# A change to a kernel

A Trainium2 kernel in raw Bass. Each change is traced through the code before it is run; then its result is given, and at the end why.

## The inputs

From the reference program:

~~~python
D_MODEL = 2048
BATCH = 1
SEQ = 256
DEPTH = 2
MEM_LEN = 256
N_MIXERS = 2
HEAD_DIM = 128
MIX_WIDTH = D_MODEL
CROSS_HEADS = 4
CROSS_WIDTH = CROSS_HEADS * HEAD_DIM
TOK_WIDTH = MIX_WIDTH - CROSS_WIDTH
CONV_WIDTH = 3
DIFF_HEAD_DIM = 64
DIFF_HEADS = TOK_WIDTH // (2 * DIFF_HEAD_DIM)
IN_WIDTH = 3 * TOK_WIDTH + CROSS_WIDTH + MIX_WIDTH
ROPE_THETA = 10000.0
RMS_EPS = 1e-6
Q_BLOCK = 128
NEG_BIG = -1e30
N_CONV_LAYERS = (DEPTH + 1) // 2
N_DIFF_LAYERS = DEPTH // 2
kernel_name = "hybrid_shortconv_diffattn_memxattn"
_drawn_inputs = setup_inputs
def setup_inputs(seed: int = 0) -> dict:
    key = jax.random.key(seed)
    ks = jax.random.split(key, 14)
    f32 = jnp.float32
    x = jax.random.normal(ks[0], (BATCH, SEQ, D_MODEL), f32)
    mem = jax.random.normal(ks[1], (BATCH, MEM_LEN, D_MODEL), f32)
    offsets = jax.random.randint(ks[2], (BATCH, 1), 0, 1024, dtype=jnp.int32)
    positions = offsets + jnp.arange(SEQ, dtype=jnp.int32)[None, :]
    pre_norm = 1.0 + 0.05 * jax.random.normal(ks[3], (DEPTH, D_MODEL), f32)
    post_norm = 1.0 + 0.05 * jax.random.normal(ks[4], (DEPTH, D_MODEL), f32)
    mem_norm = 1.0 + 0.05 * jax.random.normal(ks[5], (DEPTH, D_MODEL), f32)
    w_in = jax.random.normal(ks[6], (DEPTH, D_MODEL, IN_WIDTH), f32) * D_MODEL ** -0.5
    w_kv_mem = jax.random.normal(ks[7], (DEPTH, D_MODEL, 2 * CROSS_WIDTH), f32) * D_MODEL ** -0.5
    w_out = jax.random.normal(ks[8], (DEPTH, MIX_WIDTH, D_MODEL), f32) * MIX_WIDTH ** -0.5
    conv_w = jax.random.normal(ks[9], (N_CONV_LAYERS, TOK_WIDTH, CONV_WIDTH), f32) * CONV_WIDTH ** -0.5
    diff_lambda = 0.1 * jax.random.normal(ks[10], (N_DIFF_LAYERS, 4, DIFF_HEAD_DIM), f32)
    diff_subln = 1.0 + 0.05 * jax.random.normal(ks[11], (N_DIFF_LAYERS, 2 * DIFF_HEAD_DIM), f32)
    return {"x": x, "mem": mem, "positions": positions, "pre_norm": pre_norm,
            "post_norm": post_norm, "mem_norm": mem_norm, "w_in": w_in,
            "w_kv_mem": w_kv_mem, "w_out": w_out, "conv_w": conv_w,
            "diff_lambda": diff_lambda, "diff_subln": diff_subln}
def setup_inputs(seed=0):
    import zlib
    import numpy as np
    out = dict(_drawn_inputs(seed))
    spreads = {}
    factors = {'mem_norm': 8.0, 'diff_lambda': 4.473, 'diff_subln': 8.0}
    for name, (base, spread) in spreads.items():
        noise = np.random.default_rng([zlib.crc32(name.encode()), seed]).standard_normal(out[name].shape)
        drawn = base * np.exp(spread * noise) if base else spread * noise
        out[name] = __import__('jax').numpy.asarray(drawn.astype(out[name].dtype))
    for name, factor in factors.items():
        out[name] = (out[name] * factor).astype(out[name].dtype)
    return out
~~~

## The kernel

This version passes the check below. Parts that the changes do not touch are left out, as marked.

~~~python
import math
import numpy as np
import concourse.bass as bass
from concourse import mybir
D_MODEL, SEQ, MEM_LEN, DEPTH = 2048, 256, 256, 2
HEAD_DIM, CROSS_HEADS, DIFF_DIM, CONV_WIDTH = 128, 4, 64, 3
CROSS_WIDTH = CROSS_HEADS * HEAD_DIM
TOK_WIDTH = D_MODEL - CROSS_WIDTH
ROPE_THETA, RMS_EPS, NEG_BIG = 10000.0, 1e-6, -1e30
P = 128
KT = D_MODEL // P
TT = SEQ // P
BCOLS = 256
# ... lines 14 to 16 left out
B_UNITS = KT * BCOLS // UNIT
A_UNITS = KT * ACOLS // UNIT
B_KT = KT // B_UNITS
A_KT = KT // A_UNITS
PAIRS = TOK_WIDTH // BCOLS
# ... lines 22 to 40 left out
G_PAIR, U_PAIR = 43, 208
G_XG1, U_XG1 = 61, 280
# ... lines 43 to 48 left out
class Steps:
    def __init__(self, eng, sem, base=0):
        self.eng, self.sem, self.base, self.n = eng, sem, base, 0
    def did(self, ins):
        ins.then_inc(self.sem, 1)
        self.n += 1
    def need(self):
        if isinstance(self.base, int) and self.base + self.n == 0:
            return
        self.eng.wait_ge(self.sem, self.base + self.n)
def build(nc, x_in, mem_in, positions, pre_norm, post_norm, mem_norm, w_in, w_kv_mem, w_out,
# ... lines 60 to 64 left out
    XA = sb("hT_split", [P, KT, 2 * SEQ], f32r)
# ... lines 66 to 69 left out
    XB = sb("memT_split", [P, KT, 2 * MEM_LEN], f32r)
    L1 = nc.alloc_sbuf_tensor_at("layer1_area", [P, KT * 2 * MEM_LEN], f32, offset=xb_at).ap()
    xres = sb("x_residual", [P, TT, D_MODEL])
# ... lines 73 to 88 left out
    convw = sb("convw", [P, 2 * PAIRS * CONV_WIDTH])
    cols = sb("columns", [P, 96])
    mem_raw = S.rearrange("p (t d) -> p t d", t=TT)
    y_all = S.rearrange("p (t d) -> p t d", t=TT)
    V = S[:, 0:TT * TOK_WIDTH].rearrange("p (t d) -> p t d", t=TT)
    tanh1 = S[:, 3072:3584].rearrange("p (c t) -> p c t", c=2)
    br1 = S[:, 3584:4096].rearrange("p (c t) -> p c t", c=2)
    xprob = [a[:, 0:2048].rearrange("p (h k) -> p h k", h=2 * CROSS_HEADS) for a in (S, L1)]
    xprobT = [a[:, 2048:4096].rearrange("p (h k) -> p h k", h=CROSS_HEADS) for a in (S, L1)]
    crossT1 = L1[:, 7168:8192].rearrange("p (h t) -> p h t", h=CROSS_HEADS)
    def l1(at):
        return L1[:, at:at + 512]
    qT, qrot, kT, krot = l1(0), l1(512), l1(1024), l1(1536)
    sgate = [l1(2048).rearrange("p (c t) -> p c t", c=2), l1(2560).rearrange("p (c t) -> p c t", c=2)]
    prob = L1[:, 3072:4608].rearrange("p (h m k) -> p h m k", h=2, m=2)
    probT = L1[:, 4608:5376].rearrange("p (h k) -> p h k", h=2)
    o_sb = l1(5376).rearrange("p (g e) -> p g e", g=4)
    o_sq = l1(5888).rearrange("p (g e) -> p g e", g=4)
    val1 = l1(6400).rearrange("p (c t) -> p c t", c=2)
    gpost = area[:, 0:D_MODEL]
    xin = area[:, 0:512].rearrange("p (c t) -> p c t", c=2)
    val0 = area[:, 512:1024].rearrange("p (c t) -> p c t", c=2)
    conv = area[:, 1024:1536].rearrange("p (c t) -> p c t", c=2)
    upad = area[:, 1536:2052].rearrange("p (c t) -> p c t", c=2)
    xg_flat = xgate.rearrange("p h t -> p (h t)")
# ... lines 114 to 120 stand in the diff
    mem_rstd, x_rstd, y_rstd = cols[:, 4:6], cols[:, 6:8], cols[:, 8:10]
    lam_dot, lam_exp, neg_lam = cols[:, 10:12], cols[:, 12:14], cols[:, 14:15]
    ss = cols[:, 16:24]
    y_ss = cols[:, 24:32]
    rs_v, rs_t, rs_i = cols[:, 32:36], cols[:, 36:40], cols[:, 40:44]
    xmax, xnegmax, xsum, xrcp = (cols[:, 44 + 8 * i:52 + 8 * i] for i in range(4))
    o_rstd = cols[:, 76:80]
    subg_raw, o_eps = cols[:, 80:81], cols[:, 82:86]
    y_root, y_part, y_half, root_begun = cols[:, 86:88], cols[:, 88:90], cols[:, 90:92], cols[:, 92:93]
    ps = nc.alloc_psum_tensor("psum", [P, 8, 512], f32).ap()
    def banks(s):
        return ps[:, 2 * s:2 * s + 2, :]
    score = ps[:, 4:8, :].rearrange("p (m b) c -> p m b c", b=2)
    score1 = score[:, :, 0, :].rearrange("p m (h k) -> p m h k", h=2)
    score0 = score[:, :, 1, 0:256].rearrange("p m (h k) -> p m h k", h=2)
    def sem(name):
        return nc.alloc_semaphore(name)
    raw_loaded = [sem(f"raw_loaded{i}") for i in range(SLOTS)]
    hi_ready, lo_ready = sem("hi_ready"), sem("lo_ready")
    unit_done, half_done = sem("unit_done"), sem("half_done")
    small_copied = sem("small_copied")
    bank_free = sem("bank_free")
    mem_loaded = [sem(f"mem_loaded{i}") for i in range(4)]
    x_loaded, rows_loaded, misc_loaded = sem("x_loaded"), sem("rows_loaded"), sem("misc_loaded")
    gpost_loaded, rot_loaded, out_stored = sem("gpost_loaded"), sem("rot_loaded"), sem("out_stored")
    late_loaded = sem("positions_lambda_loaded")
    mem_squared, x_squared, x_new = sem("mem_squared"), sem("x_squared"), sem("x_new")
    y_squared, y_taken = sem("y_squared"), sem("y_taken")
    ident_step, const_ready = sem("ident_step"), sem("const_ready")
    tr_done, tr_hi, tr_lo = sem("tr_done"), sem("tr_hi"), sem("tr_lo")
    mem_kept, mem1_hi, mem1_lo = sem("mem_kept"), sem("mem1_hi"), sem("mem1_lo")
    norm_turned, norm_ready = sem("norm_turned"), sem("norm_ready")
    diag_ready, row_done, row_copied = sem("diag_ready"), sem("row_done"), sem("row_copied")
    xs_ready = sem("xs_ready")
    angle_ready, table_ready = sem("angle_ready"), sem("table_ready")
    km_ready = sem("km_ready")
    xs_done, xmax_ready, xexp_done, xprob_ready = (sem("xscore_done"), sem("xmax_ready"),
                                                   sem("xexp_done"), sem("xprob_ready"))
    xt_done, xpt_ready, xo_done, xo_taken = sem("xturn_done"), sem("xprobT_ready"), sem("xout_done"), sem("xout_taken")
    tanh_done, branch_ready = sem("tanh_done"), sem("branch_ready")
    rope_done, s_done, max_ready, exp_done = sem("rope_done"), sem("score_done"), sem("max_ready"), sem("exp_done")
    w_ready, wt_done, wt_ready = sem("weights_ready"), sem("weights_turned"), sem("weightsT_ready")
    pv_done, o_copied, on_ready, n_done, o_taken = sem("pv_done"), sem("o_copied"), sem("o_normed"), sem("o_turned"), sem("o_taken")
    out_ready = sem("out_ready")
    part_ready, root_ready = sem("y_part_ready"), sem("y_root_ready")
    dve_step = sem("dve_step")
    X_SCALE, D_SCALE = HEAD_DIM ** -0.5, DIFF_DIM ** -0.5
# ... lines 168 to 170 left out
    def _(sp):
        def unit(u, slot, dst, src):
            if not isinstance(u, int) or u >= SLOTS:
                sp.wait_ge(lo_ready, u - SLOTS + 1)
            sp.dma_start(dst, src).then_inc(raw_loaded[slot], 16)
        def column_group(u, w, col, at={}):
            w = w.rearrange("(k p) n -> p k n", p=P)
            for n in range(B_UNITS):
                if n in at:
                    at[n]()
                unit(u + n, n % SLOTS, raw[:, n % SLOTS, :].rearrange("p (k c) -> p k c", k=B_KT),
                     w[:, B_KT * n:B_KT * (n + 1), bass.ds(col, BCOLS)])
# ... lines 183 to 189 left out
        def load_mem(i):
            sp.dma_start(mem_raw[:, :, 512 * i:512 * (i + 1)], mem_v[:, :, 512 * i:512 * (i + 1)])\
              .then_inc(mem_loaded[i], 16)
        def load_rest():
            sp.dma_start(xres, x_in[0].rearrange("(t p) d -> p t d", p=P)).then_inc(x_loaded, 16)
            sp.dma_start(cols[:, 0:2], rope_consts).then_inc(misc_loaded, 16)
            sp.dma_start(subg_raw, diff_subln[0].rearrange("(p a) -> p a", a=1)).then_inc(misc_loaded, 16)
            sp.dma_start(convw.rearrange("p (t k) -> p t k", k=CONV_WIDTH),
                         conv_w[0].rearrange("(t p) k -> p t k", p=P)).then_inc(misc_loaded, 16)
        first_loads = {i: lambda i=i: load_mem(i) for i in range(4)}
        other_loads = {1: load_rest}
        def memory(l, u):
            for i in range(2):
                column_group(u + B_UNITS * i, w_kv_mem[l], BCOLS * i, at=first_loads if l + i == 0 else
                             other_loads if l == 0 else {})
            row_group(u + 2 * B_UNITS, w_kv_mem[l], CROSS_WIDTH, in_order)
        memory(0, U_KM0)
        for i in range(2):
            column_group(U_QM0 + B_UNITS * i, w_in[0], QM_COL + BCOLS * i)
        for i in range(2):
            column_group(U_XG0 + B_UNITS * i, w_in[0], XGATE_COL + BCOLS * i)
        with sp.Fori(0, PAIRS) as j:
            for g, col in enumerate((0, 2 * TOK_WIDTH, TOK_WIDTH, GATE_COL)):
                column_group(j * (4 * B_UNITS) + (U_MIX + B_UNITS * g), w_in[0], j * BCOLS + col)
        for g in range(4):
            row_group(U_OUT0 + A_UNITS * g, w_out[0], ACOLS * g, OUT_ORDER)
        memory(1, U_KM1)
        for i in range(2):
            column_group(U_QM1 + B_UNITS * i, w_in[1], QM_COL + BCOLS * i)
        for g in range(3):
            row_group(U_V + A_UNITS * g, w_in[1], 2 * TOK_WIDTH + ACOLS * g, in_order)
        def swap_halves(G, src, dst):
            sp.wait_ge(bank_free, G + 1)
            for b in range(4):
                o = 32 * (b ^ 1)
                sp.dma_start(dst[32 * b:32 * b + 32, :], src[o:o + 32, :]).then_inc(rot_loaded, 16)
        def pair(p, first=False):
            for g, col in enumerate((0, TOK_WIDTH, GATE_COL)):
                column_group(p * (3 * B_UNITS) + (U_PAIR + B_UNITS * g), w_in[1], p * BCOLS + col)
                if g == 0 and not first:
                    swap_halves(p * 3 + (G_PAIR - 2), kT, krot)
            swap_halves(p * 3 + G_PAIR, qT, qrot)
        pair(0, first=True)
        with sp.Fori(1, PAIRS) as p:
            pair(p)
        column_group(U_XG1, w_in[1], XGATE_COL)
        swap_halves(G_PAIR + 3 * PAIRS - 2, kT, krot)
        column_group(U_XG1 + B_UNITS, w_in[1], XGATE_COL + BCOLS)
        for g in range(4):
            row_group(U_OUT1 + A_UNITS * g, w_out[1], ACOLS * g, OUT_ORDER)
        for n, (t, lo_col, hi_col) in enumerate(STORES):
            sp.wait_ge(out_ready, n + 1)
            sp.dma_start(out[0, P * t:P * (t + 1), lo_col:hi_col], xres[:, t, lo_col:hi_col]).then_inc(out_stored, 16)
        sp.wait_ge(out_stored, 16 * len(STORES))
    @block.gpsimd
    def _(pool):
        nc.gpsimd.memset(ident, 0.0).then_inc(ident_step, 1)
        nc.gpsimd.memset(mask, 0.0).then_inc(ident_step, 1)
        nc.gpsimd.memset(ones, 1.0).then_inc(const_ready, 1)
        pool.wait_ge(ident_step, 2)
        nc.gpsimd.affine_select(out=ident, in_=ident, compare_op=ALU.not_equal, fill=1.0, base=0,
                                pattern=[[-1, P]], channel_multiplier=1).then_inc(const_ready, 1)
        nc.gpsimd.affine_select(out=mask, in_=mask, compare_op=ALU.is_ge, fill=NEG_BIG, base=0,
                                pattern=[[-1, P]], channel_multiplier=1).then_inc(const_ready, 1)
    @block.tensor
    def _(pe):
        mm = nc.tensor.matmul
        def first_bank_wait(G):
            if not isinstance(G, int) or G >= 2:
                pe.wait_ge(bank_free, G - 1)
        def column_group(G, u, s, X, x_steps=None, at={}):
            first_bank_wait(G)
            for n in range(B_UNITS):
                if n in at:
                    at[n]()
                if x_steps is not None:
                    pe.wait_ge(tr_lo, x_steps + 2 * (n + 1))
                pe.wait_ge(lo_ready, u + n + 1)
                hi = whi[:, n % SLOTS, :].rearrange("p (k c) -> p k c", k=B_KT)
                lo = wlo[:, n % SLOTS, :].rearrange("p (k c) -> p k c", k=B_KT)
                for k in range(B_KT):
                    kt = B_KT * n + k
                    for c in range(2):
                        o = banks(s)[:, c, :]
                        mm(o, hi[:, k, P * c:P * (c + 1)], X[:, kt, :], start=kt == 0, stop=False)
                        last = mm(o[:, SEQ:], lo[:, k, P * c:P * (c + 1)], X[:, kt, 0:SEQ],
                                  start=False, stop=kt == KT - 1)
                last.then_inc(unit_done, 1)
        def row_group(G, u, s, X, order, before=None, at={}, half_first=False):
            first_bank_wait(G)
            steps = [(n, (0, 1)) for n in range(A_UNITS)]
            if half_first:
                steps = steps[:-SLOTS] + [(n, (t,)) for t in range(TT) for n in range(A_UNITS - SLOTS, A_UNITS)]
            for n, tiles in steps:
# ... lines 284 to 291 left out
                for k in range(A_KT):
                    for t in tiles:
# ... lines 294 to 297 left out
                        first, final = n == 0 and k == 0, n == len(order) - 1 and k == A_KT - 1
                        mm(o, xl, hi[:, k, :], start=first, stop=False)
                        mm(o, xh, lo[:, k, :], start=False, stop=False)
                        last = mm(o, xh, hi[:, k, :], start=False, stop=final)
                if 1 in tiles:
                    last.then_inc(unit_done, 1)
                elif n == A_UNITS - 1:
                    last.then_inc(half_done, 1)
        def turn(n, src, ready=None):
# ... lines 307 to 312 left out
            for k in range(2):
                kt = 2 * (n % STEPS) + k
                for t in range(TT):
                    last = nc.tensor.transpose(ps[:, 4 + n % 4, 256 * k + P * t:256 * k + P * (t + 1)],
                                               src[:, t, P * kt:P * (kt + 1)], ident)
            last.then_inc(tr_done, 1)
        def cross_scores(l):
            pe.wait_ge(km_ready, l + 1)
            for h in range(CROSS_HEADS):
                for t in range(TT):
                    last = mm(ps[:, 4 + h, 256 * t:256 * (t + 1)], qmT[:, h, P * t:P * (t + 1)],
                              kmT[:, h, :], start=True, stop=True)
            last.then_inc(xs_done, 1)
        def cross_turn(l):
            pe.wait_ge(xprob_ready, l + 1)
            for h in range(CROSS_HEADS):
                for m in range(MEM_LEN // P):
                    for t in range(TT):
                        last = nc.tensor.transpose(ps[:, 4 + h, 256 * m + P * t:256 * m + P * (t + 1)],
                                                   xprob[l][:, 2 * h + t, P * m:P * (m + 1)], ident)
                last.then_inc(xt_done, 1)
        def cross_values(l):
            pe.wait_ge(xpt_ready, 4 * (l + 1))
            for h in range(CROSS_HEADS):
                for m in range(MEM_LEN // P):
                    last = mm(ps[:, 4 + h // 2, 256 * (h % 2):256 * (h % 2) + 256],
                              vm[:, m, P * h:P * (h + 1)], xprobT[l][:, h, 256 * m:256 * (m + 1)],
                              start=m == 0, stop=m == 1)
            last.then_inc(xo_done, 1)
# ... lines 342 to 352 left out
        def turns_of(first, steps, src, ready=None):
            def run():
                if ready:
                    ready()
                for n in steps:
                    turn(first + n, src)
            return run
        mem_turns(0, 1, 2, 3)
        column_group(G_KM0, U_KM0, 0, XB, x_steps=N_MEM0,
                     at={1: lambda: mem_turns(4, 5), 2: lambda: mem_turns(6, 7)})
# ... lines 363 to 365 left out
        for t in range(TT):
            last = mm(ps[:, 7, P * t:P * (t + 1)], ones, diag[:, P * t:P * (t + 1)], start=True, stop=True)
        last.then_inc(row_done, 1)
# ... lines 369 to 373 left out
        column_group(G_QM0, U_QM0, 1, XA, x_steps=N_X)
        column_group(G_QM0 + 1, U_QM0 + B_UNITS, 0, XA)
        column_group(G_XG0, U_XG0, 1, XA)
        pe.wait_ge(bank_free, G_QM0 + 2)
        cross_scores(0)
        column_group(G_XG0 + 1, U_XG0 + B_UNITS, 0, XA)
        cross_turn(0)
        with pe.Fori(0, PAIRS) as j:
            for g in range(4):
                column_group(j * 4 + (G_MIX + g), j * (4 * B_UNITS) + (U_MIX + B_UNITS * g),
                             (G_MIX + g) % 2, XA)
# ... lines 385 to 393 left out
        for g in range(4):
            if g >= 2:
                y_wait(g - 2)
            row_group(G_OUT0 + g, U_OUT0 + A_UNITS * g, (G_OUT0 + g) % 2, XC, OUT_ORDER,
                      before=branch_wait({0: PAIRS - 1, 5: PAIRS + 1}))
# ... lines 399 to 406 left out
        column_group(G_QM1, U_QM1, G_QM1 % 2, XA, x_steps=N_H1)
        column_group(G_QM1 + 1, U_QM1 + B_UNITS, (G_QM1 + 1) % 2, XA)
        for g in range(3):
            row_group(G_V + g, U_V + A_UNITS * g, (G_V + g) % 2, XA, in_order)
# ... lines 411 to 417 left out
        def diff_turn(p):
            pe.wait_ge(w_ready, p + 1)
            for h in range(2):
                for b in range(3):
                    last = nc.tensor.transpose(ps[:, 4 + h, P * b:P * (b + 1)],
                                               prob[:, h, 0, P * b:P * (b + 1)], ident)
            last.then_inc(wt_done, 1)
        def diff_values(p):
            pe.wait_ge(wt_ready, p + 1)
            for h in range(2):
                o = ps[:, 6, 256 * h:256 * (h + 1)]
                v = [V[:, t, bass.ds(p * (2 * P) + P * h, P)] for t in range(TT)]
                mm(o[:, 0:P], probT[:, h, 0:P], v[0], start=True, stop=True)
                mm(o[:, P:], probT[:, h, P:2 * P], v[0], start=True, stop=False)
                last = mm(o[:, P:], probT[:, h, 2 * P:], v[1], start=False, stop=True)
            last.then_inc(pv_done, 1)
        def diff_out_turn(p):
            pe.wait_ge(on_ready, p + 1)
            for g in range(4):
                last = nc.tensor.transpose(ps[:, 7, P * g:P * (g + 1)], o_sb[:, g, :], ident)
            last.then_inc(n_done, 1)
        def diff_scores(p, first=False):
# ... lines 440 to 458 stand in the diff
        with pe.Fori(2, PAIRS, 2) as p:
            pair(p, G_PAIR % 2)
            pair(p + 1, (G_PAIR + 1) % 2)
        column_group(G_XG1, U_XG1, G_XG1 % 2, XA, at={1: lambda: diff_scores(PAIRS - 1)})
        column_group(G_XG1 + 1, U_XG1 + B_UNITS, (G_XG1 + 1) % 2, XA,
                     at={2: lambda: diff_turn(PAIRS - 1), 3: lambda: diff_values(PAIRS - 1)})
        done0 = PAIRS + 1
        for g in range(4):
            if g >= 2:
                y_wait(4 + g - 2)
            row_group(G_OUT1 + g, U_OUT1 + A_UNITS * g, (G_OUT1 + g) % 2, XC, OUT_ORDER,
                      before=branch_wait({0: done0 + PAIRS - 1, 5: done0 + PAIRS, 6: done0 + PAIRS + 1,
                                          7: done0 + PAIRS + 2}),
                      at={4: lambda: diff_out_turn(PAIRS - 1)} if g == 0 else {},
                      half_first=g == 3)
    @block.scalar
    def _(act):
        run = nc.scalar.activation
# ... lines 477 to 497 left out
        def column_group(G, u, s, at={}):
            ahead(u, B_UNITS, at)
            take_small(G, u, s)
        def row_group(G, u, s, outs, scale=None, at={}):
# ... lines 502 to 509 left out
        def out_group(i, u, s, at={}):
            ahead(u, min(A_UNITS, UNITS - (u + SLOTS)), at)
            for t in range(TT):
# ... lines 513 to 531 left out
        def squares(src, junk, dst, done):
            run(junk, src, ACT.Square, accum_out=dst).then_inc(done, 1)
        def turned(n, X, g0):
            act.wait_ge(tr_done, n + 1)
            for k in range(2):
                kt = 2 * (n % STEPS) + k
                last = run(X[:, kt, 0:256], ps[:, 4 + n % 4, 256 * k:256 * (k + 1)], ACT.Copy,
                           scale=gT[:, g0 + kt:g0 + kt + 1])
            last.then_inc(tr_hi, 1)
# ... lines 541 to 544 left out
        def scaled_again(steps):
            for n in steps:
                act.wait_ge(mem_kept, n + 1)
                for kt in (2 * n, 2 * n + 1):
                    last = run(XB[:, kt, 0:256], memT[:, kt, :], ACT.Copy, scale=gT[:, 3 * KT + kt:3 * KT + kt + 1])
                last.then_inc(mem1_hi, 1)
# ... lines 551 to 559 left out
        def steps_of(first, steps, X, g0):
            return lambda: [turned(first + n, X, g0) for n in steps]
# ... lines 562 to 569 left out
        for t in range(TT):
# ... lines 571 to 577 left out
        for t in range(TT):
            act.wait_ge(*((x_squared, 1) if t else (mem_squared, 2)))
            squares(xres[:, t, :], gpost, ss[:, 2 + t:3 + t], x_squared)
        row_group(G_VM0, U_VM0, 0, vm, scale=mem_rstd,
                  at={4: steps_of(N_X, range(4), XA, 0), 6: steps_of(N_X, range(4, 8), XA, 0)})
# ... lines 583 to 588 left out
        def tanh_of(G, src, dst):
            act.wait_ge(bank_free, G + 1)
            run(dst, src, ACT.Tanh, scale=0.5).then_inc(tanh_done, 1)
# ... lines 592 to 597 left out
        with act.Fori(0, PAIRS) as j:
# ... lines 599 to 602 left out
        act.wait_ge(branch_ready, PAIRS + 1)
        act.dma_start(gpost, post_norm[0:1, :].partition_broadcast(P)[:, 0, :]).then_inc(gpost_loaded, 16)
# ... lines 605 to 607 left out
        for t in range(TT):
            act.wait_ge(x_new, t + 1)
            squares(xres[:, t, :], y_all[:, t, :], ss[:, 2 + t:3 + t], x_squared)
        act.dma_start(gpost, post_norm[1:2, :].partition_broadcast(P)[:, 0, :]).then_inc(gpost_loaded, 16)
        column_group(G_KM1 + 1, U_KM1 + B_UNITS, (G_KM1 + 1) % 2)
        row_group(G_VM1, U_VM1, G_VM1 % 2, vm, scale=mem_rstd,
                  at={1: steps_of(N_H1, range(4), XA, KT), 4: steps_of(N_H1, range(4, 8), XA, KT)})
# ... lines 615 to 641 left out
        def exps(p):
            act.wait_ge(max_ready, p + 1)
            for m in range(2):
                for h in range(2):
                    for t in range(TT):
                        i = 4 * m + 2 * h + t
                        run(prob[:, h, m, P * t:P * (1 + 2 * t)], (score0 if t == 0 else score1)[:, m, h, :],
                            ACT.Exp, bias=xnegmax[:, i:i + 1], scale=D_SCALE,
                            accum_out=xsum[:, i:i + 1]).then_inc(exp_done, 1)
        def pair(p, s, first=False):
            G, u = p * 3 + G_PAIR, p * (3 * B_UNITS) + U_PAIR
            column_group(G, u, s, at={} if first else {2: lambda: exps(p - 1)})
            column_group(G + 1, u + B_UNITS, 1 - s,
                         at={} if first else {2: lambda: take_weights(p - 1), 3: lambda: take_values(p - 1)})
            column_group(G + 2, u + 2 * B_UNITS, s)
            tanh_of(G + 2, val1, tanh1)
        pair(0, G_PAIR % 2, first=True)
        with act.Fori(1, PAIRS - 1, 2) as p:
            pair(p, (G_PAIR + 1) % 2)
            pair(p + 1, G_PAIR % 2)
        pair(PAIRS - 1, (G_PAIR + 1) % 2)
        column_group(G_XG1, U_XG1, G_XG1 % 2, at={2: lambda: exps(PAIRS - 1)})
        tanh_of(G_XG1, val1, tanh1)
        column_group(G_XG1 + 1, U_XG1 + B_UNITS, (G_XG1 + 1) % 2,
                     at={2: lambda: take_weights(PAIRS - 1), 3: lambda: take_values(PAIRS - 1)})
        tanh_of(G_XG1 + 1, val1, tanh1)
# ... lines 668 to 670 left out
    def _(dve):
        V_ = nc.vector
        MULT, ADD, SUB, MAX, MIN = ALU.mult, ALU.add, ALU.subtract, ALU.max, ALU.min
# ... lines 674 to 679 left out
        def combine(G, columns, u, s, dst):
            dve.wait_ge(lo_ready, u + (SLOTS + B_UNITS))
            dve.wait_ge(small_copied, columns + 1)
            V_.tensor_tensor(dst, banks(s)[:, :, 0:SEQ], small, ADD).then_inc(bank_free, 1)
# ... lines 684 to 688 left out
        def column_group(G, columns, u, s, dst, at={}):
            ahead(u, B_UNITS, at)
            combine(G, columns, u, s, dst)
        def row_group(u, at={}):
            ahead(u, min(A_UNITS, UNITS - (u + SLOTS)), at)
        def turned(n, X, g0):
            dve.wait_ge(tr_hi, n + 1)
            for k in range(2):
                kt = 2 * (n % STEPS) + k
                last = V_.scalar_tensor_tensor(X[:, kt, 256:512], ps[:, 4 + n % 4, 256 * k:256 * (k + 1)],
                                               gT[:, g0 + kt:g0 + kt + 1], X[:, kt, 0:256].bitcast(f32),
                                               MULT, SUB)
            last.then_inc(tr_lo, 1)
        def scaled_again(steps):
            for n in steps:
                dve.wait_ge(mem1_hi, n + 1)
                for kt in (2 * n, 2 * n + 1):
                    last = V_.scalar_tensor_tensor(XB[:, kt, 256:512], memT[:, kt, :],
                                                   gT[:, 3 * KT + kt:3 * KT + kt + 1], XB[:, kt, 0:256].bitcast(f32),
                                                   MULT, SUB)
                last.then_inc(mem1_lo, 1)
        def rsqrt(st, dst, total, count, eps=None):
            w = dst.shape[1]
            v, t, i = rs_v[:, 0:w], rs_t[:, 0:w], rs_i[:, 0:w].bitcast(i32)
            st.need()
            if eps is None:
                st.did(V_.tensor_scalar(v, total, 1.0 / count, RMS_EPS, MULT, ADD))
            else:
                st.did(V_.scalar_tensor_tensor(v, total, 1.0 / count, eps, MULT, ADD))
            st.need()
            st.did(V_.tensor_scalar(i, v.bitcast(i32), 1, None, ALU.logical_shift_right))
            st.need()
            st.did(V_.tensor_scalar(dst.bitcast(i32), i, -1.0, float(0x5f3759df), MULT, ADD))
            for _ in range(3):
                st.need()
                st.did(V_.tensor_tensor(t, dst, dst, MULT))
                st.need()
                st.did(V_.scalar_tensor_tensor(t, t, -0.5, v, MULT, MULT))
                st.need()
                st.did(V_.scalar_tensor_tensor(dst, t, 1.5, dst, ADD, MULT))
        def split_branch(st, src, k):
            hi_v, lo_v = XC[:, k, 0:SEQ], XC[:, k, SEQ:]
            st.need()
            st.did(V_.tensor_scalar(hi_v, src, 1.0, None, MULT))
            st.need()
            V_.tensor_tensor(lo_v, src, hi_v.bitcast(f32), SUB).then_inc(branch_ready, 1)
        st = Steps(dve, dve_step)
# ... lines 736 to 738 left out
        def steps_of(first, steps, X, g0):
            return lambda: [turned(first + n, X, g0) for n in steps]
        def op(ins):
            st.did(ins)
# ... lines 743 to 748 left out
        def mem_stat():
# ... lines 750 to 753 left out
            for t in range(TT):
# ... lines 755 to 766 left out
        def scale_x(count, dst):
# ... lines 768 to 770 left out
            for t in range(TT):
                V_.tensor_scalar(dst[:, t, :], xres[:, t, :], x_rstd[:, t:t + 1], None, MULT).then_inc(xs_ready, 1)
        row_group(U_VM0, at={0: take_row, 1: lambda: scale_x(2, xres), 4: steps_of(N_X, range(4), XA, 0),
                             6: steps_of(N_X, range(4, 8), XA, 0)})
# ... lines 775 to 781 left out
        def silu_twice(tanhs, tanh, gate, dst):
            dve.wait_ge(tanh_done, tanhs)
            return V_.scalar_tensor_tensor(dst, tanh, 1.0, gate, ADD, MULT)
# ... lines 785 to 788 left out
        def cross_normalise(l):
            dve.wait_ge(xexp_done, 8 * (l + 1))
            op(V_.reciprocal(xrcp, xsum))
            for g in range(8):
                last = V_.tensor_scalar(xprob[l][:, g, :], xprob[l][:, g, :], xrcp[:, g:g + 1], None, MULT)
                if g < 7:
                    st.did(last)
            last.then_inc(xprob_ready, 1)
# ... lines 797 to 803 left out
        with dve.Fori(0, PAIRS) as j:
            st = Steps(dve, dve_step, before_mix + j * MIX_STEPS)
            G, c, u = j * 4 + G_MIX, j * 4 + columns_before(G_MIX, 1), j * (4 * B_UNITS) + U_MIX
            def mixer_group(g, dst):
                column_group(G + g, c + g, u + B_UNITS * g, (G_MIX + g) % 2, dst)
# ... lines 809 to 811 left out
            st.did(V_.tensor_tensor(upad[:, :, 2:], val0, xin, MULT))
            st.need()
            for i in range(CONV_WIDTH):
                for t in range(2):
                    tap = convw[:, bass.ds(j * (2 * CONV_WIDTH) + (CONV_WIDTH * t + i), 1)]
                    uk = upad[:, t, i:i + SEQ]
                    if i == 0:
                        st.did(V_.tensor_scalar(conv[:, t, :], uk, tap, None, MULT))
                    else:
                        st.did(V_.scalar_tensor_tensor(conv[:, t, :], uk, tap, conv[:, t, :], MULT, ADD))
                st.need()
            mixer_group(2, val0)
            st.did(V_.tensor_tensor(conv, conv, val0, MULT))
            mixer_group(3, val0)
            st.did(silu_twice(j + 3, xin, val0, val0))
            st.need()
            st.did(V_.scalar_tensor_tensor(val0, val0, 0.5, conv, MULT, MULT))
            split_branch(st, val0, bass.ds(j * 2, 2))
            assert st.n == MIX_STEPS, st.n
        st = Steps(dve, dve_step, before_mix + PAIRS * MIX_STEPS)
        dve.wait_ge(xo_done, 1)
        cross_o = ps[:, 4:6, :].rearrange("p b (h t) -> p (b h) t", h=2)
        op(V_.scalar_tensor_tensor(xg_flat, ps[:, 4:6, :].rearrange("p b c -> p (b c)"), 0.5, xg_flat, MULT, MULT))
        split_branch(st, xgate, slice(12, 16))
        def out_group(i, u, s, at={}):
# ... lines 837 to 839 left out
            dve.wait_ge(gpost_loaded, 16 * (l + 1))
            part = slice(ACOLS * g, ACOLS * (g + 1))
            V_.tensor_tensor(y_all[:, 1, part], banks(s)[:, 1, :], gpost[:, part], MULT).then_inc(y_taken, 1)
            dve.wait_ge(y_squared, 2 * i + 1)
            V_.tensor_tensor(y_all[:, 0, part], banks(s)[:, 0, :], gpost[:, part], MULT).then_inc(bank_free, 1)
        def y_norm():
            op(V_.tensor_reduce(ss[:, 0:2], y_ss.rearrange("p (t g) -> p t g", t=TT), AX, ADD))
            rsqrt(st, y_rstd, ss[:, 0:2], D_MODEL)
            st.need()
        for g in range(4):
            out_group(g, U_OUT0 + A_UNITS * g, (G_OUT0 + g) % 2)
        dve.wait_ge(y_squared, 8)
        dve.wait_ge(bank_free, G_OUT0 + 4)
        y_norm()
        dve.wait_ge(x_loaded, 32)
        def add_y(t):
            V_.scalar_tensor_tensor(xres[:, t, :], y_all[:, t, :], y_rstd[:, t:t + 1], xres[:, t, :], MULT, ADD)\
              .then_inc(x_new, 1)
        column_group(G_KM1, columns_before(G_KM1, 5), U_KM1, G_KM1 % 2, kmT[:, 0:2, :],
                     at={1: lambda: add_y(0), 2: lambda: add_y(1)})
        column_group(G_KM1 + 1, columns_before(G_KM1, 5) + 1, U_KM1 + B_UNITS, (G_KM1 + 1) % 2, kmT[:, 2:4, :],
# ... lines 861 to 869 stand in the diff
        row_group(U_V)
        cross_max(1)
        cross_normalise(1)
        def angles():
            dve.wait_ge(late_loaded, 16 * 2)
            op(V_.tensor_copy(sinT, pos_i))
            op(V_.tensor_scalar(sinT, sinT, inv_freq, None, MULT))
            op(V_.tensor_scalar(turns, sinT, 1.0 / (2 * math.pi), ROUND, MULT, ADD))
            op(V_.tensor_scalar(turns, turns, ROUND, None, SUB))
            for part in TWO_PI:
                op(V_.scalar_tensor_tensor(sinT, turns, -part, sinT, MULT, ADD))
            op(V_.tensor_scalar(sinT, sinT, PI_BELOW, -PI_BELOW, MIN, MAX))
            op(V_.tensor_scalar(neg, sinT, -1.0, None, MULT))
            op(V_.tensor_tensor(neg, sinT, neg, MIN))
            op(V_.tensor_scalar(sinT, sinT, rope_sign, None, MULT))
            op(V_.tensor_scalar(cosT, neg, 1.0, math.pi / 2, MULT, ADD))
            for i in range(2):
                st.did(V_.tensor_tensor_reduce(turns[:, 64 * i:64 * (i + 1)], lam_in[:, 128 * i:128 * i + 64],
                                               lam_in[:, 128 * i + 64:128 * i + 128], 1.0, 0.0, MULT, ADD,
                                               lam_dot[:, i:i + 1]))
            st.need()
            V_.memset(cols[:, 95:96], 0.0).then_inc(angle_ready, 1)
        row_group(U_V + A_UNITS, at={4: angles})
        row_group(U_V + 2 * A_UNITS)
        dve.wait_ge(table_ready, 1)
        op(V_.tensor_tensor(neg_lam, lam_exp[:, 1:2], lam_exp[:, 0:1], SUB))
        op(V_.tensor_scalar(neg_lam, neg_lam, LAMBDA_INIT, None, SUB))
        dve.wait_ge(xo_done, 2)
        V_.tensor_copy(crossT1, cross_o).then_inc(xo_taken, 1)
        cos2 = cosT.unsqueeze(1).broadcast_to([P, 2, SEQ])
        sin2 = sinT.unsqueeze(1).broadcast_to([P, 2, SEQ])
# ... lines 901 to 914 stand in the diff
            st.need()
            V_.tensor_tensor(o_sb, o_sb, o_rstd.unsqueeze(2).broadcast_to([P, 4, P]), MULT)\
              .then_inc(on_ready, 1)
        def out_take(st, p, parity):
            dve.wait_ge(n_done, p + 1)
            V_.scalar_tensor_tensor(br1, two(ps[:, 7, :]), subg, sgate[parity], MULT, MULT).then_inc(o_taken, 1)
            dve.wait_ge(o_taken, p + 1)
            split_branch(st, br1, bass.ds(p * 2, 2))
        def softmax_max(st, p):
            dve.wait_ge(s_done, p + 1)
            for sc in (score0, score1[:, :, :, P:]):
                st.did(V_.tensor_tensor(sc, sc, mask4, ADD))
            st.need()
            mx = xmax.rearrange("p (m h t) -> p m h t", m=2, h=2)
            st.did(V_.tensor_reduce(mx[:, :, :, 0], score0, AX, MAX))
            st.did(V_.tensor_reduce(mx[:, :, :, 1], score1, AX, MAX))
            st.need()
            V_.tensor_scalar(xnegmax, xmax, -D_SCALE, None, MULT).then_inc(max_ready, 1)
        def softmax_weights(st, p):
            dve.wait_ge(exp_done, p * 8 + 8)
            sum0, rcp1 = xsum[:, 0:4], xrcp[:, 4:8]
            st.did(V_.reciprocal(rcp1, xsum[:, 4:8]))
            st.did(V_.scalar_tensor_tensor(o_eps, sum0, RMS_EPS, sum0, MULT, MULT))
            st.need()
            st.did(V_.scalar_tensor_tensor(rcp1, rcp1, neg_lam, sum0, MULT, MULT))
            st.need()
            for h in range(2):
                for t in range(TT):
                    seg = slice(P * t, P * (1 + 2 * t))
                    last = V_.scalar_tensor_tensor(prob[:, h, 0, seg], prob[:, h, 1, seg],
                                                   rcp1[:, 2 * h + t:2 * h + t + 1], prob[:, h, 0, seg],
                                                   MULT, ADD)
# ... lines 947 to 960 stand in the diff
            dve.wait_ge(bank_free, G + 3)
            st.did(silu_twice(p + (PAIRS + 3), tanh1, val1, sgate[parity]))
        pair(st, 0, G_PAIR % 2, 0, first=True)
        before_pairs, TWO_PAIR_STEPS = st.base + st.n, 2 * (4 + 12 + 1 + 8)
        with dve.Fori(1, PAIRS - 1, 2) as p:
            st = Steps(dve, dve_step, before_pairs + (p - 1) * (TWO_PAIR_STEPS // 2))
            pair(st, p, (G_PAIR + 1) % 2, 1)
            pair(st, p + 1, G_PAIR % 2, 0)
            assert st.n == TWO_PAIR_STEPS, st.n
        st = Steps(dve, dve_step, before_pairs + (PAIRS - 2) * (TWO_PAIR_STEPS // 2))
        pair(st, PAIRS - 1, (G_PAIR + 1) % 2, 1)
        def cross_branch(i, tanhs):
            G = G_XG1 + i
            dve.wait_ge(bank_free, G + 1)
            op(silu_twice(tanhs, tanh1, val1, val1))
            op(V_.scalar_tensor_tensor(val1, val1, 0.5, crossT1[:, 2 * i:2 * i + 2, :], MULT, MULT))
            split_branch(st, val1, slice(12 + 2 * i, 14 + 2 * i))
        columns = columns_before(G_XG1, 9)
# ... lines 979 to 989 stand in the diff
            op(V_.tensor_reduce(y_half, y_ss.rearrange("p (t g) -> p t g", t=TT)[:, :, 0:3], AX, ADD))
            V_.tensor_scalar(y_part, y_half, 1.0 / D_MODEL, RMS_EPS, MULT, ADD).then_inc(part_ready, 1)
        row_group(U_OUT1 + 3 * A_UNITS, at={2: y_known})
        part, last_banks = slice(3 * ACOLS, 4 * ACOLS), banks((G_OUT1 + 3) % 2)
        def y_minus_half(t):
            dve.wait_ge(y_squared, 15 + t)
            op(V_.tensor_scalar(rs_v[:, t:t + 1], y_ss[:, 4 * t + 3:4 * t + 4], 1.0 / D_MODEL, y_part[:, t:t + 1],
                                MULT, ADD))
            st.did(V_.tensor_scalar(y_half[:, t:t + 1], rs_v[:, t:t + 1], -0.5, None, MULT))
        def y_rstd_of(t):
            y, half, about = y_rstd[:, t:t + 1], y_half[:, t:t + 1], rs_t[:, t:t + 1]
            dve.wait_ge(root_ready, t + 1)
            op(V_.reciprocal(y, y_root[:, t:t + 1]))
            op(V_.scalar_tensor_tensor(about, y, y, half, MULT, MULT))
            op(V_.scalar_tensor_tensor(y, about, 1.5, y, ADD, MULT))
        def finish(t, lo_col, hi_col):
            cols_ = slice(lo_col, hi_col)
            V_.scalar_tensor_tensor(xres[:, t, cols_], y_all[:, t, cols_], y_rstd[:, t:t + 1],
                                    xres[:, t, cols_], MULT, ADD).then_inc(out_ready, 1)
        dve.wait_ge(bank_free, G_OUT1 + 3)
        dve.wait_ge(part_ready, 1)
        for t in range(TT):
# ... lines 1012 to 1022 left out
def kernel(**inputs):
# ... lines 1024 to 1033 left out
    d = np.arange(P) % (DIFF_DIM // 2)
    freq = np.float32(ROPE_THETA) ** (-(2 * d).astype(np.float32) / np.float32(DIFF_DIM))
    sign = np.where(np.arange(P) % DIFF_DIM < DIFF_DIM // 2, -1.0, 1.0)
# ... lines 1037 to 1042 left out
~~~

## The check

Each version is built for the chip and then run in the instruction-level simulator with its race detector on. The run must end, and the outputs must be finite and agree with the reference within bounds. A version can fail by a data race, a semaphore race, a deadlock, NaN or inf, wrong values, a read of memory that it has not written, or a refusal by the build. The simulator fills memory that was never written with NaN and refuses most reads of bytes that still belong to an earlier tile.

## Change 1, to the kernel above

~~~diff
--- before.py
+++ after.py
@@ -114,7 +114,6 @@
     norm_rows = xg_flat[0:64, 0:128]
     diag, ones = xg_flat[:, 640:896], xg_flat[:, 896:1024]
     y_junk = [xg_flat[:, 0:512], xg_flat[:, 512:1024]]
-    q_of_map = [xg_flat[:, 0:512], xg_flat[:, 512:1024]]
     pos_i, lam_in = S[:, 3072:3328].bitcast(i32), S[:, 3328:3584]
     turns, neg = S[:, 3584:3840], S[:, 3840:4096]
     inv_freq, rope_sign, subg = cols[:, 0:1], cols[:, 1:2], cols[:, 2:3]
@@ -440,19 +439,19 @@
             pe.wait_ge(rope_done, p * 2 + 2)
             if not first:
                 pe.wait_ge(o_taken, p)
-            for m in range(2):
-                for h in range(2):
-                    for t in range(TT):
-                        o = (score0 if t == 0 else score1)[:, m, h, :]
-                        last = mm(o, q_of_map[m][:, 256 * h + P * t:256 * h + P * (t + 1)],
-                                  kT[:, 256 * h:256 * h + P * (t + 1)], start=True, stop=True)
+            for h in range(2):
+                for t in range(TT):
+                    for m in range(2):
+                        o, rows = (score0 if t == 0 else score1)[:, m, h, :], slice(DIFF_DIM * m, DIFF_DIM * (m + 1))
+                        last = mm(o, qT[rows, 256 * h + P * t:256 * h + P * (t + 1)],
+                                  kT[rows, 256 * h:256 * h + P * (t + 1)], start=True, stop=True)
             last.then_inc(s_done, 1)
         def pair(p, s, first=False, second=False):
             G, u = p * 3 + G_PAIR, p * (3 * B_UNITS) + U_PAIR
             column_group(G, u, s, XA, at={} if first else {1: lambda: diff_scores(p - 1, second)})
             column_group(G + 1, u + B_UNITS, 1 - s, XA,
                          at={} if first else {2: lambda: diff_turn(p - 1), 3: lambda: diff_values(p - 1)})
-            column_group(G + 2, u + 2 * B_UNITS, s, XA, at={} if first else {3: lambda: diff_out_turn(p - 1)})
+            column_group(G + 2, u + 2 * B_UNITS, s, XA, at={} if first else {2: lambda: diff_out_turn(p - 1)})
         pair(0, G_PAIR % 2, first=True)
         pe.wait_ge(xo_taken, 1)
         pair(1, (G_PAIR + 1) % 2, second=True)
@@ -861,9 +860,6 @@
                      at={2: lambda: scale_x(4, y_all)})
         scale_keys(1)
         row_group(U_VM1, at={1: steps_of(N_H1, range(4), XA, KT), 4: steps_of(N_H1, range(4, 8), XA, KT)})
-        for m in range(2):
-            other = slice(DIFF_DIM * (1 - m), DIFF_DIM * (2 - m))
-            st.did(V_.memset(q_of_map[m][other, :], 0.0))
         for i in range(2):
             column_group(G_QM1 + i, columns_before(G_QM1, 6) + i, U_QM1 + B_UNITS * i, (G_QM1 + i) % 2,
                          qmT[:, 2 * i:2 * i + 2, :])
@@ -901,14 +897,12 @@
         mask4 = mask.unsqueeze(1).unsqueeze(1).broadcast_to([P, 2, 2, P])
         def two(ap):
             return ap.rearrange("p (c t) -> p c t", c=2)
-        def rope(st, loads, t, rot, dsts):
+        def rope(st, loads, t, rot):
             dve.wait_ge(rot_loaded, loads)
             st.did(V_.tensor_tensor(two(rot), two(rot), sin2, MULT))
             st.did(V_.tensor_tensor(two(t), two(t), cos2, MULT))
             st.need()
-            for rows, dst in dsts:
-                last = V_.tensor_tensor(dst[rows, :], t[rows, :], rot[rows, :], ADD)
-            last.then_inc(rope_done, 1)
+            V_.tensor_tensor(t, t, rot, ADD).then_inc(rope_done, 1)
         def out_norm(st, p):
             dve.wait_ge(o_copied, p * 5 + 5)
             rsqrt(st, o_rstd, ss[:, 4:8], HEAD_DIM, o_eps)
@@ -947,14 +941,16 @@
             last.then_inc(w_ready, 1)
         def pair(st, p, s, parity, first=False):
             G, c, u = p * 3 + G_PAIR, p * 3 + columns_before(G_PAIR, 9), p * (3 * B_UNITS) + U_PAIR
+            def rope_queries():
+                rope(st, p * 128 + 64, qT, qrot)
             def rope_keys():
-                rope(st, p * 128 + 128, kT, krot, [(slice(0, P), kT)])
-            in_query, in_keys, in_gate = {}, {}, {2: rope_keys}
+                rope(st, p * 128 + 128, kT, krot)
+            in_query, in_keys, in_gate = {}, {}, {0: rope_queries, 3: rope_keys}
             if not first:
-                in_query = {1: lambda: softmax_max(st, p - 1), 2: lambda: softmax_weights(st, p - 1)}
-                in_gate = {0: lambda: out_norm(st, p - 1), 2: rope_keys, 3: lambda: out_take(st, p - 1, 1 - parity)}
-            in_keys[2] = lambda: rope(st, p * 128 + 64, qT, qrot,
-                                      [(slice(64 * m, 64 * (m + 1)), q_of_map[m]) for m in range(2)])
+                in_query[1] = lambda: softmax_max(st, p - 1)
+                in_query[2] = lambda: softmax_weights(st, p - 1)
+                in_keys[3] = lambda: out_norm(st, p - 1)
+                in_gate[2] = lambda: out_take(st, p - 1, 1 - parity)
             column_group(G, c, u, s, two(qT), at=in_query)
             column_group(G + 1, c + 1, u + B_UNITS, 1 - s, two(kT), at=in_keys)
             column_group(G + 2, c + 2, u + 2 * B_UNITS, s, val1, at=in_gate)
@@ -979,11 +975,12 @@
         column_group(G_XG1, columns, U_XG1, G_XG1 % 2, val1,
                      at={1: lambda: softmax_max(st, PAIRS - 1), 2: lambda: softmax_weights(st, PAIRS - 1)})
         cross_branch(0, 2 * PAIRS + 3)
-        column_group(G_XG1 + 1, columns + 1, U_XG1 + B_UNITS, (G_XG1 + 1) % 2, val1)
+        column_group(G_XG1 + 1, columns + 1, U_XG1 + B_UNITS, (G_XG1 + 1) % 2, val1,
+                     at={3: lambda: out_norm(st, PAIRS - 1)})
         cross_branch(1, 2 * PAIRS + 4)
         for g in range(3):
             out_group(4 + g, U_OUT1 + A_UNITS * g, (G_OUT1 + g) % 2,
-                      at={0: lambda: out_norm(st, PAIRS - 1), 4: lambda: out_take(st, PAIRS - 1, 1)}
+                      at={4: lambda: out_take(st, PAIRS - 1, 1)}
                       if g == 0 else {})
         def y_known():
             dve.wait_ge(y_squared, 14)
~~~

### Trace

1. The diff, hunk by hunk.
- `q_of_map` goes: two 512-column views of `xg_flat`.
- `diff_scores`: operands become `qT[rows, ...]` and `kT[rows, ...]` with 64 rows. Loop order is h, t, m. Banks 4 to 7.
- PE `pair`: `diff_out_turn` moves from gate index 3 to 2.
- DVE: the two memsets of `q_of_map`, counted by `st.did`, go.
- `rope`: `dsts` goes and the sum lands in `t`. `rope_done` still rises once.
- DVE `pair`: query rope moves from key-group index 2 to gate index 0, key rope from gate 2 to 3, `out_norm` from gate 0 to keys 3, `out_take` from gate 3 to 2. Semaphores: `rot_loaded`, `o_copied`, `on_ready`, `n_done`.
- Tail: the last `out_norm` moves from the output group to `G_XG1 + 1`, index 3.

2. Are all users of `q_of_map` gone? Scores, memsets and the rope destinations are all rewritten. The zeros served only to mask half of the contraction; each map now contracts its own 64 rows. Map 0 takes rows 0:64 and map 1 takes rows 64:128 of both operands. This is the same sum, and both operands share start partition 0 or 64, a legal row-tile position.

3. Can two row tiles meet in one PSUM bank? The Trainium skill's PSUM page says that writes from different row tiles into one bank × quadrant collide. `score` is `ps[:, 4:8, :]` viewed as "(m b)", so bank = 4 + 2m + b, with `score1` at b=0 and `score0` at b=1.
- h=0, t=0: m=0 bank 5, m=1 bank 7.
- h=0, t=1: banks 4 and 6.
- h=1 repeats 5, 7, 4, 6.
Rows 0:64 write only banks 4 and 5; rows 64:128 write only 6 and 7. The surrounding column groups use `banks(s)`, 0 to 3. Each score is a single start/stop matmul, so clearing bits of a bank loses no partial sum. Closed by the "(m b)" view.

4. Is `qT` overwritten while scores read it? Scores of p-1 run in the PE's query group of pair p. The DVE writes `qT` in the `combine` of that group, after `in_query[1]`, where `softmax_max(st, p - 1)` does `dve.wait_ge(s_done, p + 1)` with its own argument p-1. All eight matmuls have then finished, as `last` signals and matmuls complete in order. `kT` is written a group later. At the tail, `softmax_max(st, PAIRS - 1)` also follows the last scores. Closed.

5. In-place rope: the two multiplies are counted, `st.need()` waits for both, then `V_.tensor_tensor(t, t, rot, ADD)` reads `t` and writes the same elements. Scores wait `rope_done` ≥ 2p+2, after the query and then the key addition. Closed, provided `rot_loaded` really covers the swap.

6. Step counts. A pair counts ropes 2+2 = 4, rsqrt 3+9 = 12, silu 1, `softmax_max` 4, `softmax_weights` 3, `split_branch` 1. That is 25, matching `2 * (4 + 12 + 1 + 8)` for two pairs. The removed memsets precede `before_pairs`, which is computed from `st`. Closed.

7. Unit arithmetic for the moved work. `U_XG1 - U_PAIR` = 72 over PAIRS = 6 gives 12 per pair, so `B_UNITS` = 4. SLOTS is in a left-out line. It must divide 4 for `n % SLOTS` to match the reuse distance in `lo_ready, u - SLOTS + 1`. In the passing kernel the DVE waits for the key swap at gate index 2, with `lo_ready` at most u+8+SLOTS+3, while the SP needs u+16-SLOTS to reach that swap. This requires SLOTS ≥ 3, hence SLOTS = 4.

8. Can `out_norm` at keys index 3 deadlock? It waits `o_copied`, fed by ACT `take_values` at its keys index 3 and PE `diff_values` at keys index 3. The PE needs `lo_ready` through u+7 to get there, and the DVE has already made units through about u+10. Weights were made in the query group. No cycle shows. `diff_out_turn` at gate 2 needs `on_ready`, now earlier in DVE order, and `lo_ready` u+10, already met. `out_take` at gate 2 then gets `n_done`. The tail's `out_norm` meets `diff_values` in the same index. The body of `ahead` is left out, but these pairings keep the equal-index form on both engines.

9. Now `rot_loaded`. SP issues four DMAs of +16 per swap: query swap to 128p+64, key swap to 128p+128. Take p = 0, G = 43, u = 208.
- SP loads units 208 to 219, then `swap_halves(43, qT, qrot)` waits `bank_free` ≥ 44 and issues four DMAs.
- SP then starts pair 1: units 220 to 223. The last waits `lo_ready` ≥ 223-4+1 = 220.
- `swap_halves(p * 3 + (G_PAIR - 2), kT, krot)` with p = 1 gives G = 44, waits `bank_free` ≥ 45, and issues four more.
Nothing on SP waits for `rot_loaded`.

10. Where does the DVE wait for 64? Before the change it was at key-group index 2, ahead of the `combine` that raises `bank_free` to 45. The key swap could not be issued until that wait had passed, so only the four query DMAs could meet it.
After the change, `rope_queries` sits in `in_gate[0]`, after the key `combine`. At that `combine`, `lo_ready` = 212+4+4 = 220, and the `combine` raises `bank_free` to 45. Both SP conditions can thus be met before the DVE's `dve.wait_ge(rot_loaded, 64)` passes. Eight DMAs may be in flight, worth 128 on one semaphore.

11. Does queue order save it? The Trainium skill's DMA page says that completion is not FIFO per issuing engine, and warns that two DMAs in flight on one semaphore can fill each other's count. By count, three query blocks (48) plus one key block (16) reach 64, and the key DMAs' early engine completions can fill the count while query data of `qrot` is still outstanding. The DVE would then read stale `qrot` rows and multiply `qT` in place under a DMA still reading it. No other wait covers the query swap: `bank_free` and `lo_ready` say nothing of its landing. The question from step 5 stays open and becomes the fault.

12. Middle and last trips. For p = 3, wait 448, the key swap waits `bank_free` ≥ 54, raised by the DVE's key `combine` just before the wait: same hole. For p = 5 the key swap follows `column_group(U_XG1, ...)`, whose last unit 283 needs `lo_ready` 280, reached before gate index 0: same hole. The key wait at gate 3 is sound: the next query swap needs the next query `combine`, later in DVE order.

13. Weighing. Row tiles, in-place rope, step counts and moved turns close. The unordered increments on `rot_loaded` exist in every pair. Timing may hide stale data, since the query DMAs had a whole group to land, but the ordering is absent on every schedule. The forecast is a race report at the first pair's query rope wait, a wait for 64 that key-swap increments can also meet. The consequent data race on `qrot` and `qT` ranks second.

Verdict before the run: it fails with a semaphore race (chance of passing: 8 in 100).

### Result

The version failed with a semaphore race.

~~~text
SemaphoreRace: SP (I-494) increments semaphore 118:rot_loaded from 64 to 80 and is not ordered after DVE (I-6587)'s wait for it >= 64, which can be met by SP (I-444) (incremented it to 16), SP (I-445) (incremented it to 32), SP (I-446) (incremented it to 48), SP (I-447) (incremented it to 64) and also by SP (I-445) (incremented it to 32), SP (I-446) (incremented it to 48), SP (I-447) (incremented it to 64) and this update: on hardware the wait may pass after either.
~~~

## Trying a fix

Steps 10 and 11 found it: SP I-494, raising `rot_loaded` from 64 to 80, is the first key-swap DMA; I-444 to I-447 are the query swap, and DVE I-6587 is `rope_queries`' wait for 64. Separate query and key counts keep the moved ropes.

~~~diff
--- before.py
+++ after.py
@@ -143,5 +143,5 @@
     x_loaded, rows_loaded, misc_loaded = sem("x_loaded"), sem("rows_loaded"), sem("misc_loaded")
     gpost_loaded, rot_loaded, out_stored = sem("gpost_loaded"), sem("rot_loaded"), sem("out_stored")
-    late_loaded = sem("positions_lambda_loaded")
+    late_loaded, krot_loaded = sem("positions_lambda_loaded"), sem("krot_loaded")
     mem_squared, x_squared, x_new = sem("mem_squared"), sem("x_squared"), sem("x_new")
     y_squared, y_taken = sem("y_squared"), sem("y_taken")
@@ -218,20 +218,20 @@
         for g in range(3):
             row_group(U_V + A_UNITS * g, w_in[1], 2 * TOK_WIDTH + ACOLS * g, in_order)
-        def swap_halves(G, src, dst):
+        def swap_halves(G, src, dst, loaded):
             sp.wait_ge(bank_free, G + 1)
             for b in range(4):
                 o = 32 * (b ^ 1)
-                sp.dma_start(dst[32 * b:32 * b + 32, :], src[o:o + 32, :]).then_inc(rot_loaded, 16)
+                sp.dma_start(dst[32 * b:32 * b + 32, :], src[o:o + 32, :]).then_inc(loaded, 16)
         def pair(p, first=False):
             for g, col in enumerate((0, TOK_WIDTH, GATE_COL)):
                 column_group(p * (3 * B_UNITS) + (U_PAIR + B_UNITS * g), w_in[1], p * BCOLS + col)
                 if g == 0 and not first:
-                    swap_halves(p * 3 + (G_PAIR - 2), kT, krot)
-            swap_halves(p * 3 + G_PAIR, qT, qrot)
+                    swap_halves(p * 3 + (G_PAIR - 2), kT, krot, krot_loaded)
+            swap_halves(p * 3 + G_PAIR, qT, qrot, rot_loaded)
         pair(0, first=True)
         with sp.Fori(1, PAIRS) as p:
             pair(p)
         column_group(U_XG1, w_in[1], XGATE_COL)
-        swap_halves(G_PAIR + 3 * PAIRS - 2, kT, krot)
+        swap_halves(G_PAIR + 3 * PAIRS - 2, kT, krot, krot_loaded)
         column_group(U_XG1 + B_UNITS, w_in[1], XGATE_COL + BCOLS)
         for g in range(4):
@@ -898,6 +898,6 @@
         def two(ap):
             return ap.rearrange("p (c t) -> p c t", c=2)
-        def rope(st, loads, t, rot):
-            dve.wait_ge(rot_loaded, loads)
+        def rope(st, loaded, loads, t, rot):
+            dve.wait_ge(loaded, loads)
             st.did(V_.tensor_tensor(two(rot), two(rot), sin2, MULT))
             st.did(V_.tensor_tensor(two(t), two(t), cos2, MULT))
@@ -943,7 +943,7 @@
             G, c, u = p * 3 + G_PAIR, p * 3 + columns_before(G_PAIR, 9), p * (3 * B_UNITS) + U_PAIR
             def rope_queries():
-                rope(st, p * 128 + 64, qT, qrot)
+                rope(st, rot_loaded, p * 64 + 64, qT, qrot)
             def rope_keys():
-                rope(st, p * 128 + 128, kT, krot)
+                rope(st, krot_loaded, p * 64 + 64, kT, krot)
             in_query, in_keys, in_gate = {}, {}, {0: rope_queries, 3: rope_keys}
             if not first:
~~~

Each semaphore now gains 64 per pair, and each wait needs all four of its own DMAs. The next swap of that kind waits for a `combine` later in DVE order than the wait, so no uncounted increment is unordered. The swaps use separate buffers and may overlap safely. A second fault in the moved turns or an unseen use of `rot_loaded` remains possible, but the printed order shows none. Chance of passing: 88 in 100.

The patched version passed the check.

The run confirms that separate query and key counts remove the reported race, with the rest of change 1 in place; the patched version was not run on a chip. The patch cures the fault: each rope wait now counts its own swap's four DMAs. It costs one more semaphore and takes back neither the moved ropes nor the overlap of the swaps. All hunks ran together, so none is proven alone.

## Why change 1 failed

Where DMAs raise a semaphore by equal amounts, an increment that a `>=` wait did not count is safe only when it is ordered after that wait, or after the increments that the wait counted. The second order is absent between these swaps: SP issues the key DMAs without waiting for the query DMAs to complete, and by the Trainium skill's DMA page completion is not FIFO per issuing engine. Before the change the query wait stood ahead of the key `combine`, which supplied the first. On a chip DVE could read stale `qrot` rows; not run.

The trace in hindsight. The forecast before the run was right. Step 10 decided it, and step 11 supplied the alternative count that the message lists.

Steps 7 and 8 rest on left-out lines, `SLOTS` and the body of `ahead`; the patched version's pass supports the absence of a deadlock in the moved work. In that pass the checker also reported nothing against the row tiles of step 3 or the in-place rope of step 5; that the row tiles keep to separate banks rests on the "(m b)" view. The data race on `qrot` and `qT`, ranked second, was not reported; the patched version removes its cause, since `rot_loaded` now counts query DMAs only.

To carry over. When a wait on a semaphore shared by several DMAs is moved later past an instruction that lets the next DMAs issue, check whether those DMAs' increments can also meet its count.
